# A change to a kernel

A Trainium2 kernel in raw Bass. Each change is traced through the code before it is run; then its result is given, and at the end why.

## The inputs

From the reference program:

~~~python
D_MODEL = 1024
BATCH = 1
SEQ = 512
DEPTH = 1
CHUNK = 64
SGU_BLOCK = 128
D_A = 1024
A_GROUPS = 8
A_GROUP_DIM = D_A // A_GROUPS
D_B = 1024
POOL_WINDOWS = (2, 4, 8, 16)
B_GROUPS = len(POOL_WINDOWS)
B_GROUP_DIM = D_B // B_GROUPS
D_C = 1024
CONV_WIDTH = 3
N_BRANCH = 3
SPLIT_SIZES = (D_A, D_A, D_A, D_B, D_B, D_C, D_C, D_C, D_C, N_BRANCH * D_MODEL)
N_IN = sum(SPLIT_SIZES)
SPLIT_OFFSETS = tuple(int(o) for o in np.cumsum(SPLIT_SIZES)[:-1])
RMS_EPS = 1e-6
LN_EPS = 1e-5
DEPTH_2 = 2
N_EVEN = (DEPTH_2 + 1) // 2
N_ODD = DEPTH_2 // 2
EPS = 1e-6
W_A = 1024
S5_GROUP = 16
S5_GROUPS = W_A // S5_GROUP
S5_STATE = 64
S5_DT_MIN = 1e-3
S5_DT_MAX = 1e-1
W_B = 1024
CONV_K = 31
EV_INNER = W_A + W_B
EV_IN = 2 * W_A + 3 * W_B
GLA_HEADS = 4
GLA_DV = 2048
GLA_DK = GLA_DV // 2
GLA_HK = GLA_DK // GLA_HEADS
GLA_HV = GLA_DV // GLA_HEADS
GLA_LOWRANK = 16
GLA_TAU = 16.0
GLA_CHUNK = 64
OD_IN = 2 * GLA_DK + 2 * GLA_DV + GLA_LOWRANK
_drawn_inputs = setup_inputs
def setup_inputs(seed=0):
    out = dict(first_inputs(seed))
    for name, value in second_inputs(seed + 1).items():
        if name != "x":
            out[name + "_2"] = value
    return out
def setup_inputs(seed=0):
    import zlib
    import numpy as np
    out = dict(_drawn_inputs(seed))
    spreads = {}
    factors = {'sgu_ln_g': 4.017,
     'sgu_ln_b': 8.0,
     'sgu_b': 3.22,
     'pool_b': 8.0,
     'conv_b': 8.0,
     's5_lambda_re_2': 200.0,
     's5_b_glu_2': 8.0,
     'conv_ln_b_2': 3.204,
     's5_lambda_im_2': 28.376,
     's5_log_dt_2': 30.528,
     's5_b_re_2': 38.88,
     's5_b_im_2': 39.656,
     's5_c_re_2': 39.024,
     's5_c_im_2': 38.84}
    for name, (base, spread) in spreads.items():
        noise = np.random.default_rng([zlib.crc32(name.encode()), seed]).standard_normal(out[name].shape)
        drawn = base * np.exp(spread * noise) if base else spread * noise
        out[name] = __import__('jax').numpy.asarray(drawn.astype(out[name].dtype))
    for name, factor in factors.items():
        out[name] = (out[name] * factor).astype(out[name].dtype)
    return out
~~~

## The kernel

This version passes the check below. Parts that the changes do not touch are left out, as marked.

~~~python
from contextlib import ExitStack
import numpy as np
import concourse.bass as bass
from concourse import mybir
F32 = mybir.dt.float32
F32R = mybir.dt.float32r
U32 = mybir.dt.uint32
ALU = mybir.AluOpType
ACT = mybir.ActivationFunctionType
P = 128
SEQ = 512
D = 1024
KT = D // P
TT = SEQ // P
NC = 512
RING = 4
# ... lines 17 to 20 left out
CONV_K = 31
# ... lines 22 to 34 left out
LOWRANK = 16
# ... lines 36 to 47 left out
JOBS = []
def _add(name, chunks=0, side=0, a=0, d=0, lo=None):
# ... lines 50 to 123 left out
    i = NAMES.index(name)
    return _sum(4, i) + (k if k else JOBS[i][4])
UNITS = [j[0] for j in JOBS if j[1]]
N_STATIC = _sum(1, len(JOBS))
# ... lines 128 to 134 stand in the diff
    return h * HEAD_CHUNKS + (N_STATIC + 4)
def loaded(h, at, last=False):
    before = 16 * (N_STATIC // RING) + 32
    return h * 80 + before + {V_AT: 16, R_AT: 32, QK_AT: 48 if last else 64, QK_AT + 4: 80}[at]
W_IN = {n: i * D for i, n in enumerate(
    ["a_u", "a_v", "a_z", "b_p", "b_z", "c_h", "c_b", "c_c", "c_z", "g0", "g1", "g2"])}
EV_IN = {n: i * D for i, n in enumerate(["a_in", "a_z2", "b_val", "b_gate", "b_z2"])}
class Order:
    def __init__(self, eng, sem):
        self.eng, self.sem, self.n, self.base = eng, sem, 0, 0
    def inc(self, instruction):
        instruction.then_inc(self.sem, 1)
        self.n += 1
        return self.n
    def wait(self, n=None):
        self.eng.wait_ge(self.sem, self.base + (self.n if n is None else n))
def three_branch_s5_gla_kernel(nc, a, out):
    ctx = ExitStack()
    with ctx:
        def sem(name):
            return ctx.enter_context(nc.semaphore(name))
# ... lines 156 to 166 left out
        ctx.enter_context(nc.sbuf_tensor("arena", [P, (region.top - nc.sbuf_base + 3) // 4], F32))
        def put(name, where, shape, dt=F32, skip=0):
            return nc.alloc_sbuf_tensor_at(name, [P, *shape], dt, offset=at[where] + skip, align_bytes=4)
        WR = put("WR", "WR", [RING, 2, NC])
        WH = put("WH", "WH", [RING, 2, NC], F32R)
        WL = put("WL", "WL", [RING, 2, NC], F32R)
        HH = put("HH", "HH", [KT, SEQ], F32R)
        HL = put("HL", "HL", [KT, SEQ], F32R)
        YH = put("YH", "YH", [KT, SEQ], F32R)
        YL = put("YL", "YL", [KT, SEQ], F32R)
        ident = put("ident", "ident", [P])
        PRM = put("PRM", "PRM", [8 * N_VEC])
        TMP = put("TMP", "TMP", [2, NC])
# ... lines 180 to 205 left out
        LS = put("LS", "R6", [20, PAIRS], skip=1536)
# ... lines 207 to 209 left out
        MJ = put("MJ", "SMALL", [4], skip=192)
        MJ8 = put("MJ8", "SMALL", [2, 4], skip=208)
        ST1 = put("ST1", "SMALL", [2, PAIRS])
        ST2 = put("ST2", "PRM", [2, PAIRS])
# ... lines 214 to 220 stand in the diff
        WT = [put("WT_re", "R3", [PAIRS, P]), put("WT_im", "R5", [PAIRS, P])]
        VT = [put("VT_0", "R3", [2, PAIRS // 2, P]), put("VT_1", "HL", [2, PAIRS // 2, P])]
        T6 = [put("T6_0", "R5", [PAIRS // 2, P], skip=8192), put("T6_1", "R6", [PAIRS // 2, P])]
        X1 = put("X1", "R3", [TT, D])
# ... lines 225 to 227 left out
        XN2 = put("XN2", "R5", [TT, D])
        MU = put("MU", "R6", [SEQ])
        RS = put("RS", "R6", [SEQ])
        ONES = put("ONES", "R6", [P], skip=2048)
        GLUV = put("GLUV", "R6", [2, NC], skip=4096)
        GATEV = put("GATEV", "R4", [2, NC])
        SQ = put("SQ", "R3", [KT, SEQ])
        TAB = put("TAB", "R6", [2, PAIRS, SEG_CH])
        LAM64 = put("LAM64", "R6", [3, PAIRS], skip=4096)
        Q0 = put("Q0", "R6", [2, PAIRS, SEG_CH // 2], skip=4608)
# ... lines 238 to 241 left out
        S = put("S", "YH", [2, PAIRS, NCH])
        YT = put("YT", "HH", [T4, D])
        YO = put("YO", "R2", [TT, D])
        YO2 = put("YO2", "R2", [TT, D])
# ... lines 246 to 249 left out
        LWH = put("LWH", "R4", [KT, P], F32R)
        LWL = put("LWL", "R4", [KT, P], F32R, skip=4096)
# ... lines 252 to 262 left out
        LR = put("LR", "TMP", [SEQ])
# ... lines 264 to 271 left out
        PS = ctx.enter_context(nc.psum_tensor("PS", [P, 8, NC], F32))
        def bank(name, m):
            return PS[:, 4 * (NAMES.index(name) % 2) + m, :]
# ... lines 275 to 278 left out
        w_loaded = [sem(f"w_loaded{i}") for i in range(RING)]
        w_hi, w_lo, weights_used = sem("w_hi"), sem("w_lo"), sem("weights_used")
        banks_act, banks_dve, side_done = sem("banks_act"), sem("banks_dve"), sem("side_done")
        act_seq, dve_seq, pool_seq = sem("act_seq"), sem("dve_seq"), sem("pool_seq")
        h_hi, h_lo, y_hi, y_lo = sem("h_hi"), sem("h_lo"), sem("y_hi"), sem("y_lo")
        x_in, prm_in, lam_in, c_in, b_in, sg_in, ln_in, d_in, bs_in = (sem(n) for n in (
            "x_in_unused", "prm_in", "lam_in", "c_in", "b_in", "sg_in", "ln_in", "d_in", "bs_in"))
        pw_in, x_again, frow_in, wt_in, vt_in, t6_in, x1_out, x1_in, prow0_in = (sem(n) for n in (
            "pw_in", "x_again", "frow_in", "wt_in", "vt_in", "t6_in", "x1_out", "x1_in", "prow0_in"))
        s5_out, zeros_out = sem("s5_out"), sem("zeros_out")
        x_in = [sem(f"x_in{t}") for t in range(TT)]
        zeroed, lagged, tiles_done = sem("zeroed"), sem("lagged"), sem("tiles_done")
        consts = sem("consts")
        sq0, std0, xn0 = sem("sq0"), sem("std0"), sem("xn0")
        v_std, v_done = sem("v_std"), sem("v_done")
        m_acc, sq_used, ke_done = sem("m_acc"), sem("sq_used"), sem("ke_done")
        lam_exp, lam_ang, lam_sin, lam_den, lam_rec = (sem(n) for n in (
            "lam_exp", "lam_ang", "lam_sin", "lam_den", "lam_rec"))
        pool_g, pool_w, pool_t = sem("pool_g"), sem("pool_w"), sem("pool_t")
        pool_rep = sem("pool_rep")
        sgw_masked = sem("sgw_masked")
        tmp_free = sem("tmp_free")
        ya_ready, d_ready, yb_ready, pads = sem("ya_ready"), sem("d_ready"), sem("yb_ready"), sem("pads")
        cpads = sem("cpads")
        x1_done, xn1, sq1, std1, sq2, std2 = (sem(n) for n in (
            "x1_done", "xn1", "sq1", "std1", "sq2", "std2"))
        states, conv_done = sem("states"), sem("conv_done")
        carried, states_fixed = sem("carried"), sem("states_fixed")
        ya_final, z_cent, z_sq, z_norm, z_act, ones_in = (sem(n) for n in (
            "ya_final", "z_cent", "z_sq", "z_norm", "z_act", "ones_in"))
        sq3, std3, x2_done, sq4, std4, xn2 = (sem(n) for n in ("sq3", "std3", "x2_done", "sq4", "std4", "xn2"))
        lw_in, lw_zero, lw_hi, lw_lo, gla_consts = (sem(n) for n in (
            "lw_in", "lw_zero", "lw_hi", "lw_lo", "gla_consts"))
        gu_in = sem("gu_in")
        e_abs, g_scan, e_q, e_ke, e_d, dec_in, qd_done, kx_done, qx_done = (sem(n) for n in (
            "e_abs", "g_scan", "e_q", "e_ke", "e_d", "dec_in", "qd_done", "kx_done", "qx_done"))
        lr_out, g_out, kt_out, sc_out, d_out, o_out, ot_out = (sem(n) for n in (
            "lr_out", "g_out", "kt_out", "sc_out", "d_out", "o_out", "ot_out"))
        qk_copied, v_copied, r_copied, kt_copied = (sem(n) for n in (
            "qk_copied", "v_copied", "r_copied", "kt_copied"))
        g_read, ats_copied, on_done, y2_add = (sem(n) for n in (
# ... lines 320 to 325 stand in the diff
            return PRM[:, c:c + n]
        def tokens(dram):
            return dram.rearrange("(t p) d -> p t d", p=P)
        def correction(b, ri, q, slot):
            seg = S[:, :, FB * b:FB * b + FB, :].rearrange("p r g (s j) -> p r g s j", j=SEG_CH)
            shape = [P, FB, SEG - 1, SEG_CH - 1]
            return (FIX[:, slot], seg[:, ri, :, 1:SEG, 0:SEG_CH - 1],
                    TAB[:, q, FB * b:FB * b + FB, 0:SEG_CH - 1].unsqueeze(2).to_broadcast(shape),
                    seg[:, ri ^ q, :, 0:SEG - 1, SEG_CH - 1:SEG_CH].to_broadcast(shape),
                    ALU.subtract if (ri, q) == (0, 1) else ALU.add)
        x_d = tokens(a["x"][0])
        ctx.enter_context(nc.allow_non_contiguous_dma(reason="small S5 tables, loaded once"))
        block = ctx.enter_context(nc.Block())
        @block.sync
        def _(sp):
# ... lines 341 to 358 left out
            def chunk(n, src, first=False):
                slot = n % RING
                if n >= RING:
                    sp.wait_ge(w_lo, n - RING + 1)
                sp.dma_start(WR[:, slot, :, :], src.rearrange("(k p) n -> p k n", p=P)).then_inc(w_loaded[slot], 16)
# ... lines 364 to 369 left out
            def unit(name, src, col0):
                for q in range(4):
                    chunk(chunks_before(name) + q, src[q * 2 * P:(q + 1) * 2 * P, col0:col0 + NC])
            def section(name, src, col0, rows=D):
                n0 = chunks_before(name + ".0")
                per = rows // (2 * P)
                if n0 < RING:
                    for u in range(2):
                        if u:
                            c_tables()
                        for q in range(per):
                            chunk(n0 + u * per + q, src[q * 2 * P:(q + 1) * 2 * P, col0 + u * NC:col0 + (u + 1) * NC])
                    return
                with sp.Fori(0, 2) as u:
                    for q in range(per):
                        slot = q % RING
                        sp.wait_ge(w_lo, u * per + (n0 + q - RING + 1))
                        sp.dma_start(WR[:, slot, :, :],
                                     src[q * 2 * P:(q + 1) * 2 * P, bass.ds(u * NC + col0, NC)]
# ... lines 389 to 401 stand in the diff
            halves_out(d_g[:, 0], lambda h: GRE[h, :, 1:5, :].rearrange("p r t q -> p r (t q)"), s5_out)
            halves_out(d_g[:, 1], lambda h: GNI[h, :, 1:5, :].rearrange("p r t q -> p r (t q)"), s5_out)
            sp.wait_ge(banks_act, act_after("w_t.3"))
# ... lines 405 to 407 left out
            section("b_p", w_in, W_IN["b_p"])
# ... lines 409 to 414 left out
            section("b_z", w_in, W_IN["b_z"])
            section("g1", w_in, W_IN["g1"])
# ... lines 417 to 433 left out
            sp.wait_ge(zeros_out, 16 * 10)
# ... lines 435 to 454 left out
            sp.wait_ge(weights_used, used_after("b_z2.1"))
# ... lines 456 to 460 left out
            sp.dma_start(X1[:, :, :], tokens(d_x1)).then_inc(x1_in, 16)
            sp.wait_ge(ya_final, 8)
            sp.dma_start(LWR[:, :, :], a["od_w_in_2"][0][:, 6 * D:6 * D + LOWRANK].rearrange("(k p) n -> p k n", p=P)).then_inc(lw_in, 16)
            section("pw", a["conv_w_pw_2"][0], 0)
            section("ev_b", ev_out[D:2 * D, :], 0)
            sp.wait_ge(weights_used, used_after("pw.1"))
            sp.dma_start(PROW0[:, :], a["norm_post_2"][0:1, :].broadcast_to([P, D])).then_inc(prow0_in, 16)
            od_in, od_out = a["od_w_in_2"][0], a["od_w_out_2"][0]
            def head_chunk(n, j, pieces):
                sp.wait_ge(w_lo, n + (j - RING + 1))
                for c0, width, src in pieces:
                    sp.dma_start(WR[:, j % RING, :, c0:c0 + width],
                                 src.rearrange("(k p) n -> p k n", p=P)).then_inc(w_loaded[j % RING], 16)
# ... lines 474 to 478 left out
            def gu_rows(h):
                sp.dma_start(GU[0:LOWRANK, :], a["gla_w_gate_up_2"][0][:, bass.ds(h * HK, HK)]).then_inc(gu_in, 16)
                sp.dma_start(GU[LOWRANK:LOWRANK + 1, :], a["gla_b_gate_2"][0:1, bass.ds(h * HK, HK)]).then_inc(gu_in, 16)
# ... lines 482 to 507 left out
        def _(pool):
# ... lines 509 to 610 left out
            pool.memset(MJ8[:, 0, 1:2], 0.0).then_inc(pool_g, 1)
# ... lines 612 to 633 left out
            pool.wait_ge(weights_used, used_after("w_c.1"))
# ... lines 635 to 654 left out
            pool.wait_ge(banks_act, act_after("s5_z.3"))
# ... lines 656 to 704 left out
            seq.inc(pool.memset(LR[0:32, :], 1.0))
            seq.wait()
            seq.inc(pool.affine_select(out=CMASK[:, :], in_=CMASK[:, :], compare_op=ALU.is_ge, fill=0.0, base=0,
                                       pattern=[[1, P]], channel_multiplier=-1))
# ... lines 709 to 716 stand in the diff
            state = {"chunk": 0, "hi": 0}
            lam = LS
            act.dma_start(lam[:, 0, :], a["s5_lambda_re_2"][0].rearrange("(r g) n -> (g n) r", g=2)).then_inc(lam_in, 16)
            act.dma_start(lam[:, 1, :], a["s5_lambda_im_2"][0].rearrange("(r g) n -> (g n) r", g=2)).then_inc(lam_in, 16)
# ... lines 721 to 723 left out
            def split(count=4):
                for n in range(state["chunk"], min(state["chunk"] + count, N_STATIC)):
                    act.wait_ge(w_loaded[n % RING], 16 * (n // RING + 1))
                    if n >= RING:
                        act.wait_ge(weights_used, n - RING + 1)
                    act.activation(WH[:, n % RING, :, :], WR[:, n % RING, :, :], ACT.Copy).then_inc(w_hi, 1)
                state["chunk"] = min(state["chunk"] + count, N_STATIC)
            def rms_tile(x, t, junk, sq, std):
                act.activation(junk, x, ACT.Square, accum_out=STAT[:, 0, t:t + 1]).then_inc(sq, 1)
                act.wait_ge(sq, t + 1)
                act.activation(STAT[:, 1, t:t + 1], STAT[:, 0, t:t + 1], ACT.Sqrt, scale=1.0 / D, bias=EPS[:, 0:1]).then_inc(std, 1)
            def turned(job, kt0, vec, before=None):
# ... lines 736 to 741 stand in the diff
                for m, o in enumerate(outs):
                    if waits:
                        waits(m)
                    extra = {k: v(m) for k, v in kw.items()}
                    act.activation(o, bank(job, m), func, **extra).then_inc(inc, 1)
            def via_tmp(job, func, to=TMP, **kw):
                act.wait_ge(weights_used, used_after(job))
                for m in range(4):
# ... lines 750 to 752 left out
                    act.activation(to[:, state["hi"] % 2, :], bank(job, m), func, **extra).then_inc(banks_act, 1)
                    state["hi"] += 1
            def y_halves(ready, count, src, kts):
                for kt in kts:
                    act.wait_ge(ready, count(kt))
                    act.activation(YH[:, kt, :], src(kt), ACT.Copy).then_inc(y_hi, 1)
# ... lines 759 to 763 left out
            for i, n in enumerate((116, 128, 120)):
                act.activation(PRM[:, 128 * i:128 * i + n], bank("params", i)[:, 0:n], ACT.Copy).then_inc(banks_act, 1)
            act.wait_ge(banks_act, act_after("params"))
# ... lines 767 to 788 left out
            act.activation(GRE[:, :, 0, :], bank("c_t", 0).rearrange("p (r q) -> p r q", q=S5_GROUP), ACT.Copy).then_inc(banks_act, 1)
            act.activation(GNI[:, :, 0, :], bank("c_t", 1).rearrange("p (r q) -> p r q", q=S5_GROUP), ACT.Copy,
                           scale=-1.0).then_inc(banks_act, 1)
            split()
            evac("a_u.0", [U[:, m, :] for m in range(4)], ACT.Gelu_apprx_tanh)
            split()
            evac("a_u.1", [U[:, 4 + m, :] for m in range(4)], ACT.Gelu_apprx_tanh)
# ... lines 796 to 801 stand in the diff
            act.wait_ge(pool_t, 1)
            for i in range(4):
                act.wait_ge(side_done, side_after(f"w_t.{i}"))
                for ri in range(2):
                    act.activation(WTS[0:64, ri, 8 * i:8 * i + 8, :],
                                   bank(f"w_t.{i}", 2 * ri)[0:64, :].rearrange("p (r n) -> p r n", r=8),
                                   ACT.Copy).then_inc(banks_act, 1)
            for m in range(2):
                if not m:
                    act.wait_ge(side_done, side_after("sgu_t"))
                act.activation(SGWT[:, 4 * m:4 * m + 4, :], bank("sgu_t", m).rearrange("p (g i) -> p g i", g=4),
                               ACT.Copy).then_inc(banks_act, 1)
# ... lines 814 to 818 left out
            for i in range(2):
# ... lines 820 to 822 left out
                for m in range(4):
                    half, r0 = slice(64 * (m % 2), 64 * (m % 2) + 64), 8 * (m // 2)
                    act.activation(KS[half, r0:r0 + 8, :, :], bank(f"k.{i}", m)[half, :].rearrange("p (r l q) -> p r l q", r=8, l=T4),
                                   ACT.Copy).then_inc(banks_act, 1)
# ... lines 827 to 840 left out
            act.wait_ge(weights_used, used_after("w_a.1"))
# ... lines 842 to 864 left out
            act.wait_ge(weights_used, used_after("w_b.1"))
# ... lines 866 to 872 left out
            act.wait_ge(weights_used, used_after("c_z.1"))
            for u in range(2):
                for kt in range(4 * u, 4 * u + 4):
                    act.wait_ge(m_acc, 8 + kt + 1)
                    act.activation(HH[:, kt, :], M[:, kt, :], ACT.Copy).then_inc(h_hi, 1)
                split()
            act.wait_ge(h_lo, 16)
# ... lines 880 to 895 left out
            for u in range(2):
                split()
                act.wait_ge(weights_used, used_after(f"a_in.{u}"))
                if u == 0:
                    act.wait_ge(tmp_free, 20)
                for j in range(T4):
                    act.activation(AS[:, u, :, j, :], bank(f"a_in.{u}", j).rearrange("p (g q) -> p g q", q=S5_GROUP),
                                   ACT.Copy).then_inc(banks_act, 1)
# ... lines 904 to 906 left out
            for i in range(4):
                act.wait_ge(side_done, side_after(f"s5_z.{i}"))
                for m in range(4):
                    r0 = 8 * i + 4 * (m % 2)
                    act.activation(S[:, m // 2, r0:r0 + 4, 1:NCH],
                                   bank(f"s5_z.{i}", m).rearrange("p (r c) -> p r c", c=NCH)[:, :, 0:NCH - 1],
                                   ACT.Copy).then_inc(banks_act, 1)
# ... lines 914 to 928 left out
            for i in range(2):
                act.wait_ge(side_done, side_after(f"s5_y.{i}"))
                for m in range(4):
                    kt = 4 * i + m
                    dst = YT[:, :, kt * P:(kt + 1) * P].rearrange("c t (x q) -> c x t q", q=S5_GROUP)
                    act.activation(dst, bank(f"s5_y.{i}", m).rearrange("p (x t q) -> p x t q", x=8, t=T4),
                                   ACT.Gelu_apprx_tanh).then_inc(banks_act, 1)
            for i in range(2):
                for m in range(4):
                    act.wait_ge(side_done, side_after(f"y_t.{i}", m + 1))
                    act.activation(YH[:, 4 * i + m, :].rearrange("p (c t) -> p t c", t=T4),
                                   bank(f"y_t.{i}", m).rearrange("p (t c) -> p t c", t=T4), ACT.Copy).then_inc(y_hi, 1)
            def ya_halves(kts):
                for kt in kts:
                    act.wait_ge(ya_final, kt + 1)
                    act.activation(HH[:, kt, :], YA[:, kt, :], ACT.Copy).then_inc(h_hi, 1)
# ... lines 945 to 954 left out
            act.wait_ge(h_lo, 32)
            evac("ev_a.0", [YO[:, m, 0:NC] for m in range(4)], ACT.Copy)
            act.wait_ge(sq_used, KT)
            act.activation(RS[:, :], bank("var", 0), ACT.Sqrt, bias=EPS[:, 0:1]).then_inc(banks_act, 1)
            for kt in range(KT):
                act.wait_ge(z_norm, kt + 1)
                act.activation(CP[:, kt, CPAD:], CP[:, kt, CPAD:], ACT.Silu, scale=col("ln_g2", kt),
                               bias=col("ln_b2", kt)).then_inc(z_act, 1)
                act.wait_ge(z_act, kt + 1)
                act.activation(YH[:, kt, :], CP[:, kt, CPAD:], ACT.Copy).then_inc(y_hi, 1)
            split()
            evac("ev_a.1", [YO[:, m, NC:D] for m in range(4)], ACT.Copy)
            split()
            for u in range(2):
                if u:
                    split()
                for m in range(4):
                    kt = 4 * u + m
                    act.wait_ge(banks_dve, dve_after(f"pw.{u}", m + 1))
# ... lines 974 to 1004 stand in the diff
                seq.base, seq.n = h * HSEQ_ACT, 0
                hsplit(n, V_AT, 4, loaded(h, V_AT))
                act.wait_ge(g_out, h + 1)
                for m in range(2):
                    seq.inc(act.activation(ET[:, m, :], B[m], ACT.Abs))
# ... lines 1010 to 1021 left out
                act.wait_ge(g_scan, h * 2 + 2)
                act.wait_ge(ke_done, h + 1)
                act.activation(ET[:, :, :], KX[:, :, :], ACT.Exp, scale=1.0 / GLA_TAU).then_inc(e_d, 1)
                hsplit(n, R_AT, 4, loaded(h, R_AT))
# ... lines 1026 to 1032 stand in the diff
                act.wait_ge(kt_out, h + 1)
# ... lines 1034 to 1039 stand in the diff
                act.wait_ge(o_sq, h * 4 + 4)
                act.activation(STAT[:, 1, :], STAT[:, 0, :], ACT.Sqrt, scale=1.0 / HV, bias=EPS[:, 0:1]).then_inc(o_std, 1)
                if not last:
                    hsplit(n, out_at(last), 2, loaded(h, out_at(last)))
                for m in range(4):
                    act.wait_ge(o_f, h * 4 + (m + 1))
                    act.activation(OH[:, m, :], RR[:, m, :], ACT.Copy).then_inc(o_hi, 1)
                if not last:
                    qk_out(n + 12, B)
                    hsplit(n, out_at(last) + 2, 2, loaded(h, out_at(last)))
# ... lines 1050 to 1052 left out
            for t in range(TT):
                act.wait_ge(y2_add, 8 * HEADS + 4 + t + 1)
                rms_tile(YO2[:, t, :], t, XN2[:, t, :], sq5, std5)
        @block.vector
        def _(dve):
            seq = Order(dve, dve_seq)
            state = {"chunk": 0, "via": 0}
            def split(count=4):
                for n in range(state["chunk"], min(state["chunk"] + count, N_STATIC)):
                    s = n % RING
                    dve.wait_ge(w_hi, n + 1)
                    dve.tensor_tensor(WL[:, s, :, :], WR[:, s, :, :], WH[:, s, :, :].bitcast(F32),
                                      ALU.subtract).then_inc(w_lo, 1)
                state["chunk"] = min(state["chunk"] + count, N_STATIC)
            def done(job):
                dve.wait_ge(weights_used if job in UNITS else side_done,
                            used_after(job) if job in UNITS else side_after(job))
            def tile_done(job, t, n0):
                if t < TT - 1:
                    dve.wait_ge(tiles_done, n0 + t + 1)
                else:
                    dve.wait_ge(weights_used, used_after(job))
            def rstd_tile(t):
                seq.inc(dve.reciprocal(STAT[:, 3, t:t + 1], STAT[:, 1, t:t + 1]))
                seq.wait()
            def rstd(k):
                seq.inc(dve.reciprocal(STAT[:, 3, :], STAT[:, k, :]))
                seq.wait()
            def turned(job, kt0, vec, version):
                for m in range(4):
                    kt = kt0 + m
# ... lines 1084 to 1089 stand in the diff
                    dve.tensor_tensor(YL[:, kt, :], src(kt), YH[:, kt, :].bitcast(F32), ALU.subtract).then_inc(y_lo, 1)
            def h_low(version, src, kts):
                for kt in kts:
                    dve.wait_ge(h_hi, 8 * version + kt + 1)
                    dve.tensor_tensor(HL[:, kt, :], src(kt), HH[:, kt, :].bitcast(F32), ALU.subtract).then_inc(h_lo, 1)
            def times_tmp(dsts, src=TMP):
                for i, (job, m, d) in enumerate(dsts):
                    dve.wait_ge(banks_act, act_after(job, m + 1))
                    dve.tensor_tensor(d, d, src[:, state["via"] % 2, :], ALU.mult).then_inc(tmp_free, 1)
                    state["via"] += 1
            for t in range(TT):
                dve.wait_ge(std0, t + 1)
                rstd_tile(t)
                dve.tensor_scalar(XN0[:, t, :], X[:, t, :], STAT[:, 3, t:t + 1], None, ALU.mult).then_inc(xn0, 1)
            dve.wait_ge(banks_act, act_after("params"))
# ... lines 1105 to 1108 left out
            dve.wait_ge(lam_den, 1)
            dve.reciprocal(LS[:, 18, :], LS[:, 17, :]).then_inc(lam_rec, 1)
            split()
            split()
# ... lines 1113 to 1120 stand in the diff
                dve.bn_aggr(BNA[:, t, :], BNS[:, t, :, :]).then_inc(v_std, 1)
            split()
            dve.wait_ge(v_std, 5)
            rstd(2)
            dve.wait_ge(ln_in, 32)
            n = [seq.inc(dve.tensor_scalar(V[:, t, :], V[:, t, :], BNA[:, t, 0:1], STAT[:, 3, t:t + 1],
                                           ALU.subtract, ALU.mult)) for t in range(TT)]
# ... lines 1128 to 1146 left out
            for i in range(2):
                dve.wait_ge(banks_act, act_after(f"k.{i}"))
# ... lines 1149 to 1161 left out
            def sgu_out(i):
                done(f"sgu.{i}")
                for m in range(4):
# ... lines 1165 to 1169 left out
                    dve.tensor_tensor(U[:, g, :], U[:, g, :], TMP[:, m % 2, :], ALU.mult).then_inc(ya_ready, 1)
# ... lines 1171 to 1178 left out
            def windows(k):
                w = POOL_WINDOWS[k]
                for kt in (2 * k, 2 * k + 1):
                    dve.wait_ge(banks_act, act_after(f"b_p.{kt // 4}", kt % 4 + 1))
# ... lines 1183 to 1317 left out
            def convolve(n):
                for kt, k, s in todo[conv["i"]:conv["i"] + n]:
# ... lines 1320 to 1324 left out
                    else:
                        seq.wait(conv[s])
                        last = k == CONV_K - 1
# ... lines 1328 to 1366 left out
            for i in range(2):
                for m in range(4):
# ... lines 1369 to 1372 left out
                    dve.tensor_tensor(YL[:, kt, :].rearrange("p (c t) -> p t c", t=T4), src,
                                      YH[:, kt, :].bitcast(F32).rearrange("p (c t) -> p t c", t=T4), ALU.subtract).then_inc(y_lo, 1)
# ... lines 1375 to 1379 left out
            for u in range(2):
# ... lines 1381 to 1384 left out
                for m in range(4):
                    dve.wait_ge(tmp_free, 24 + 4 * u + m + 1)
                    kt = 4 * u + m
                    if kt == 0:
                        dve.wait_ge(banks_act, act_after("a_z2.1"))
# ... lines 1390 to 1395 left out
            for kt in range(KT):
                dve.tensor_tensor(CP[:, kt, CPAD:], CP[:, kt, CPAD:], MU[:, :], ALU.subtract).then_inc(z_cent, 1)
            split()
            dve.wait_ge(banks_act, act_after("var"))
# ... lines 1400 to 1407 left out
            for u in range(2):
# ... lines 1409 to 1411 left out
                if u == 0:
                    dve.wait_ge(banks_act, act_after("b_z2.1"))
# ... lines 1414 to 1420 left out
            dve.memset(LWH[:, :, :].bitcast(F32), 0.0).then_inc(lw_zero, 1)
            dve.memset(LWL[:, :, :].bitcast(F32), 0.0).then_inc(lw_zero, 1)
            dve.wait_ge(banks_act, act_after("ev_a.1"))
            done("ev_b.0")
            for t in range(TT):
# ... lines 1426 to 1455 stand in the diff
                return v.rearrange("p k (t c i) -> p k t c i", c=2, i=CHUNK)
            def head(h, last):
                n = head_base(h)
                seq.base, seq.n = h * HSEQ_DVE + seq0, 0
                hsplit(n, V_AT + 2, 2)
                for m in range(2):
                    dve.wait_ge(e_abs, h * 2 + (m + 1))
                    dve.scalar_tensor_tensor(ET[:, m, :], B[m], 0.0, ET[:, m, :], ALU.min, ALU.subtract).then_inc(g_read, 1)
# ... lines 1464 to 1467 left out
                dve.wait_ge(qk_copied, h * 4 + 4)
# ... lines 1469 to 1473 left out
                dve.tensor_tensor(KX[:, :, :].rearrange("p k (c t) -> p (k c) t", t=CHUNK),
                                  b4[:, :, CHUNK - 1:CHUNK].to_broadcast([P, 2 * GCH, CHUNK]), b4, ALU.subtract).then_inc(g_scan, 1)
# ... lines 1476 to 1505 left out
                for t in range(TT):
                    dve.copy_predicated(ATS[:, t, :], CMASK[:, :].bitcast(U32), A[2][:, t * P:(t + 1) * P]).then_inc(ats_copied, 1)
                dve.wait_ge(ats_copied, h * 5 + 4)
                dve.tensor_copy(ATS[0:CHUNK, :, CHUNK:P],
                                A[3][0:CHUNK, 0:TT * CHUNK].rearrange("p (t i) -> p t i", i=CHUNK)).then_inc(ats_copied, 1)
# ... lines 1511 to 1523 left out
                seq.inc(dve.reciprocal(STAT[:, 3, :], STAT[:, 1, :]))
                seq.wait()
                for m in range(TT):
                    dve.tensor_scalar(ON[:, m, :], A[m], STAT[:, 3, m:m + 1], None, ALU.mult).then_inc(on_done, 1)
                if not last:
                    hsplit(n, out_at(last), 2)
                dve.wait_ge(rr_in, h * 4 + 4)
                for m in range(4):
                    dve.wait_ge(ot_out, h * 4 + (m + 1))
                    dve.tensor_tensor(RR[:, m, :], A[m], RR[:, m, :], ALU.mult).then_inc(o_f, 1)
                for m in range(4):
                    dve.wait_ge(o_hi, h * 4 + (m + 1))
# ... lines 1536 to 1541 stand in the diff
                        hsplit(n, HEAD_CHUNKS + V_AT, 2)
                    dve.wait_ge(weights_used, n + (out_at(last) + 2 * (u + 1)))
                    for t in range(TT):
                        dve.tensor_tensor(YO2[:, t, u * NC:(u + 1) * NC], (B, A)[u][t], YO2[:, t, u * NC:(u + 1) * NC],
                                          ALU.add).then_inc(y2_add, 1)
                assert seq.n == HSEQ_DVE
# ... lines 1548 to 1550 left out
            seq.base, seq.n = 0, seq0 + HEADS * HSEQ_DVE
            dve.wait_ge(prow1_in, 16)
            for t in range(TT):
                dve.wait_ge(std5, t + 1)
                rstd_tile(t)
                seq.inc(dve.scalar_tensor_tensor(YO2[:, t, :], YO2[:, t, :], STAT[:, 3, t:t + 1], PROW1[:, :], ALU.mult, ALU.mult))
                seq.wait()
                dve.tensor_tensor(YO2[:, t, :], X1[:, t, :], YO2[:, t, :], ALU.add).then_inc(fin, 1)
        @block.tensor
        def _(pe):
            state = {"n": 0}
            def free(name, skip=True):
                i = NAMES.index(name)
                if i < 2:
                    return
                prev = JOBS[i - 2]
                if _sum(3, i - 1):
                    pe.wait_ge(banks_act, _sum(3, i - 1))
                if _sum(4, i - 1):
                    pe.wait_ge(banks_dve, _sum(4, i - 1))
                if prev[5]:
                    pe.wait_ge(h_lo if prev[5][0] == "h" else y_lo, prev[5][1])
            halves = ((0, 0), (0, 1), (1, 0))
            def unit(n0, out_banks, acts, kt_ready, rows, tok=None, slot0=0, per=4, chunks=None, bank_ready=None,
                     by_tile=False):
                if by_tile:
                    for m in range(4):
                        for q in range(4):
                            if m == 0:
                                pe.wait_ge(w_lo, n0 + (q + 1))
                            for kk in range(2):
                                kt = 2 * q + kk
                                if m == 0:
                                    kt_ready(kt)
                                for i, (wi, ai) in enumerate(halves):
                                    mm = pe.matmul(out_banks[m], tok(acts(kt)[ai], m), (WH, WL)[wi][:, q, kk, :],
                                                   start=(kt == 0 and i == 0), stop=(kt == KT - 1 and i == 2))
                            if m == 3:
                                mm.then_inc(weights_used, 1)
                            elif q == 3:
                                mm.then_inc(tiles_done, 1)
                    return
                for q in chunks or range(per):
                    s = (slot0 + q) % RING
                    pe.wait_ge(w_lo, n0 + (q + 1))
                    for kk in range(2):
                        kt = 2 * q + kk
                        kt_ready(kt)
                        for m in range(4):
                            if bank_ready and kt == 0:
                                bank_ready(m)
                            for i, (wi, ai) in enumerate(halves):
                                w, x = (WH, WL)[wi], acts(kt)[ai]
                                if rows:
                                    st, mv = tok(x, m), w[:, s, kk, :]
                                else:
                                    st, mv = w[:, s, kk, m * P:(m + 1) * P], x
                                mm = pe.matmul(out_banks[m], st, mv, start=(kt == 0 and i == 0), stop=(kt == 2 * per - 1 and i == 2))
                    mm.then_inc(weights_used, 1)
# ... lines 1610 to 1615 left out
            def ready(s, version):
                return lambda kt: pe.wait_ge(s, 8 * version + min(kt, 7) + 1)
            H, Y = acts_of(HH, HL), acts_of(YH, YL)
            def section(name, acts, r, rows=False, tok=tile, per=4, units=(0, 1), by_tile=False):
                for u in units:
                    job = f"{name}.{u}"
                    free(job)
                    unit(chunks_before(job), [bank(job, m) for m in range(4)], acts, r if u == 0 else (lambda kt: None),
                         rows, tok, per=per, by_tile=by_tile and u == 1)
            def run(names, acts, r):
# ... lines 1626 to 1632 left out
                for p in prev:
                    if p:
                        pe.wait_ge(h_lo if p[0] == "h" else y_lo, p[1])
                with pe.Fori(0, len(names)) as s:
                    for u in range(2):
                        if need[u][0]:
                            pe.wait_ge(banks_act, s * da + need[u][0])
# ... lines 1640 to 1702 left out
            for i in range(2):
                free(f"sgu.{i}")
                if i == 0:
                    pe.wait_ge(banks_act, act_after("sgu_t"))
# ... lines 1707 to 1740 left out
            for u in range(2):
                pe.wait_ge(banks_act, act_after(f"a_in.{u}"))
# ... lines 1743 to 1750 left out
            for i in range(4):
                free(f"s5_z.{i}")
                pe.wait_ge(banks_act, act_after("s5_t.0" if i < 2 else "s5_t.1"))
# ... lines 1754 to 1775 left out
            for i in range(2):
                pe.wait_ge(banks_act, act_after("s5_y.1"))
                turn(f"y_t.{i}", [[(YT[:, t, (4 * i + m) * P:(4 * i + m + 1) * P], None) for t in range(T4)] for m in range(4)])
            section("glu", Y, ready(y_lo, 3))
            pe.wait_ge(ones_in, 1)
            pe.wait_ge(conv_done, 8)
            free("mean")
# ... lines 1783 to 1785 left out
            section("ev_a", H, ready(h_lo, 3), rows=True, units=(0,))
            free("var")
            for kt in range(KT):
                pe.wait_ge(z_sq, kt + 1)
                mm = pe.matmul(bank("var", 0), ONES[:, :], SQ[:, kt, :], start=(kt == 0), stop=(kt == KT - 1))
                mm.then_inc(sq_used, 1)
            section("ev_a", H, ready(h_lo, 3), rows=True, units=(1,))
            section("pw", Y, ready(y_lo, 4))
# ... lines 1794 to 1815 stand in the diff
                pe.wait_ge(qk_copied, h * 4 + 4)
                unit(n + V_AT, A, H, nowait, True, tile, bank_ready=lambda m: pe.wait_ge(y2_add, h * 8 + (4 + m + 1)))
                pe.wait_ge(g_read, h * 2 + 2)
                unit(n + R_AT, B, H, nowait, False)
                pe.wait_ge(v_copied, h * 4 + 4)
                pe.wait_ge(kx_done, h + 1)
                for t in range(TT):
                    for k in range(2):
                        mm = pe.transpose(A[t // 2][:, ((t % 2) * 2 + k) * P:((t % 2) * 2 + k + 1) * P],
                                          KX[:, k, t * P:(t + 1) * P], ident[:, :])
                mm.then_inc(kt_out, 1)
                for t in range(TT):
                    for k in range(2):
                        pe.matmul(A[2][:, t * P:(t + 1) * P], KE[:, k, t * P:(t + 1) * P], QD[:, k, t * P:(t + 1) * P],
                                  start=(k == 0), stop=(k == 1))
                for t in range(TT):
                    for k in range(2):
                        mm = pe.matmul(A[3][0:CHUNK, t * CHUNK:(t + 1) * CHUNK], KD1[:, k, t, :],
# ... lines 1834 to 1857 left out
                if not last:
                    pe.wait_ge(st_done, h * HST + HST)
                    unit(n + QK_AT, B, H, nowait, False, chunks=(0, 1))
# ... lines 1861 to 1865 left out
                if not last:
                    unit(n + QK_AT, B, H, nowait, False, chunks=(2, 3))
                O = acts_of(OH, OL)
                o_ready = lambda kt: pe.wait_ge(o_lo, h * 4 + (kt + 1))
                free_b = None if last else lambda m: pe.wait_ge(qk_copied, h * 4 + (4 + m + 1))
# ... lines 1871 to 1874 left out
                unit(n + (out_at(last) + 2), A, O, nowait, True, tile, slot0=2, per=2)
# ... lines 1876 to 1893 left out
~~~

## The check

Each version is built for the chip and then run in the instruction-level simulator with its race detector on. The run must end, and the outputs must be finite and agree with the reference within bounds. A version can fail by a data race, a semaphore race, a deadlock, NaN or inf, wrong values, a read of memory that it has not written, or a refusal by the build. The simulator fills memory that was never written with NaN and refuses most reads of bytes that still belong to an earlier tile. The race detector takes semaphore waits and drains, with what follows from them, as order. Queue order serves between TensorE's matmuls and transposes, except in the row-tile case below; on another engine it does not order a compute instruction's write after an earlier compute instruction's read, whatever the distance. It also counts as data races, when nothing orders them, two engines on one PSUM bank and 32-partition quadrant, reads included; two matmuls from different row tiles of one tiling mode into one bank and quadrant; and two Pool instructions in which different Q7 cores both read or both write the same 16 partitions, the cores being counted from each operand's start partition. A wait on an engine's compute instruction covers its earlier compute instructions. Most reads of SBUF or PSUM bytes last written under another tensor's name are refused, padding included.

## Change 1, to the kernel above

~~~diff
--- before.py
+++ after.py
@@ -128,7 +128,7 @@
 HEAD_CHUNKS = 16
 V_AT, R_AT, QK_AT = 0, 4, 8
 HST = 5
-HSEQ_ACT, HSEQ_DVE = 4, 12
+HSEQ_ACT, HSEQ_DVE = 6, 12
 def out_at(last):
     return QK_AT if last else QK_AT + 4
 def head_base(h):
@@ -214,7 +214,7 @@
         STAT = put("STAT", "SMALL", [4, 4], skip=272)
         BNA = put("BNA", "SMALL", [4, 2], skip=336)
         EPS = put("EPS", "SMALL", [2], skip=368)
-        BNS = put("BNS", "TMP", [TT, 2, 6])
+        BNS = put("BNS", "R6", [TT, 2, 6])
         CP = put("CP", "R1", [KT, CPAD + SEQ])
         UT = put("UT", "R2", [PAIRS, NCH])
         YA = put("YA", "R2", [KT, SEQ])
@@ -320,6 +320,7 @@
             "g_read", "ats_copied", "on_done", "y2_add"))
         o_sq, o_std, o_f, o_hi, o_lo, rr_in, st_done = (sem(n) for n in (
             "o_sq", "o_std", "o_f", "o_hi", "o_lo", "rr_in", "st_done"))
+        y2_zero = sem("y2_zero")
         sq5, std5, fin, fin_out, prow1_in = sem("sq5"), sem("std5"), sem("fin"), sem("fin_out"), sem("prow1_in")
         def col(name, kt, n=1):
             c = 8 * VEC[name] + kt
@@ -389,13 +390,13 @@
                                      .rearrange("(k p) n -> p k n", p=P)).then_inc(w_loaded[slot], 16)
             w_in, ev_in = a["w_in"][0], a["ev_w_in_2"][0]
             section("a_v", w_in, W_IN["a_v"])
+            section("a_u", w_in, W_IN["a_u"])
             sp.wait_ge(zeroed, 1)
             for m in (d_wt[:, 0], d_wt[:, 1], d_g[:, 0], d_g[:, 1], d_tm):
                 for g in range(2):
                     rows, cols = slice(64 * g, 64 * g + 64), slice(64 - 64 * g, P - 64 * g)
                     sp.dma_start(m[rows, :, cols],
                                  TMP[rows, 0, 0:64].unsqueeze(1).to_broadcast([64, PAIRS, 64])).then_inc(zeros_out, 16)
-            section("a_u", w_in, W_IN["a_u"])
             section("a_z", w_in, W_IN["a_z"])
             section("g0", w_in, W_IN["g0"])
             sp.wait_ge(pool_g, 1)
@@ -709,8 +710,9 @@
             seq.inc(pool.memset(SMASK[:, :].rearrange("p (c t) -> p c t", t=CHUNK)[:, :, 0:1], 0.0))
             seq.wait()
             pool.memset(CMASK[0:CHUNK, CHUNK:P], 0.0).then_inc(gla_consts, 1)
+            pool.memset(MJ8[:, 0, 2:3], 0.0).then_inc(y2_add, 8)
             pool.wait_ge(xn2, 4)
-            pool.memset(YO2[:, :, :], 0.0).then_inc(y2_add, 8)
+            pool.memset(YO2[:, :, :], 0.0).then_inc(y2_zero, 1)
         @block.scalar
         def _(act):
             seq = Order(act, act_seq)
@@ -736,6 +738,11 @@
                 for m in range(4):
                     act.wait_ge(side_done, side_after(job, m + 1))
                     act.activation(HH[:, kt0 + m, :], bank(job, m), ACT.Copy, scale=col(vec, kt0 + m)).then_inc(h_hi, 1)
+            def hsplit(n, j0, count, value):
+                for j in range(j0, j0 + count):
+                    act.wait_ge(w_loaded[j % RING], value)
+                    act.wait_ge(weights_used, n + (j - RING + 1))
+                    act.activation(WH[:, j % RING, :, :], WR[:, j % RING, :, :], ACT.Copy).then_inc(w_hi, 1)
             def evac(job, outs, func, waits=None, inc=banks_act, **kw):
                 act.wait_ge(weights_used if job in UNITS else side_done,
                             used_after(job) if job in UNITS else side_after(job))
@@ -796,6 +803,7 @@
             act.wait_ge(v_std, 4)
             act.activation(STAT[:, 2, :], BNA[:, :, 1], ACT.Sqrt, bias=EPS[:, 1:2]).then_inc(v_std, 1)
             split()
+            act.wait_ge(zeros_out, 16 * 10)
             via_tmp("a_z.0", ACT.Silu)
             split()
             via_tmp("a_z.1", ACT.Silu)
@@ -974,31 +982,31 @@
                     act.activation(HH[:, kt, :], BZ[:, kt, :], ACT.Copy).then_inc(h_hi, 1)
             split()
             act.wait_ge(h_lo, 40)
+            w0 = 16 * (N_STATIC // RING) + 32
             for t in range(TT):
                 act.wait_ge(banks_dve, dve_after("ev_b.1", t + 1))
                 rms_tile(YO[:, t, :], t, XN2[:, t, :], sq3, std3)
+                if t == TT - 1:
+                    hsplit(N_STATIC, 0, 1, w0)
                 act.wait_ge(x2_done, t + 1)
                 rms_tile(X1[:, t, :], t, XN2[:, t, :], sq4, std4)
+            hsplit(N_STATIC, 1, 1, w0)
             turned("u2_t.0", 0, "norm_pre1")
+            hsplit(N_STATIC, 2, 1, w0)
             turned("u2_t.1", 4, "norm_pre1")
+            hsplit(N_STATIC, 3, 1, w0)
             act.wait_ge(lw_in, 16)
             act.wait_ge(lw_zero, 2)
             act.activation(LWH[:, :, 0:LOWRANK], LWR[:, :, :], ACT.Copy).then_inc(lw_hi, 1)
             act.wait_ge(gla_consts, 1)
             act.wait_ge(lr_out, 1)
-            act.activation(LR[0:LOWRANK, :], bank("lr", 0)[0:LOWRANK, :], ACT.Copy).then_inc(banks_act, 1)
+            act.activation(LR[0:LOWRANK, :], PS[0:LOWRANK, 0, :], ACT.Copy).then_inc(banks_act, 1)
             A, B = [PS[:, m, :] for m in range(4)], [PS[:, 4 + m, :] for m in range(4)]
-            def hsplit(n, j0, count, value):
-                for j in range(j0, j0 + count):
-                    act.wait_ge(w_loaded[j % RING], value)
-                    act.wait_ge(weights_used, n + (j - RING + 1))
-                    act.activation(WH[:, j % RING, :, :], WR[:, j % RING, :, :], ACT.Copy).then_inc(w_hi, 1)
             def qk_out(n, banks):
                 act.wait_ge(weights_used, n)
                 for m in range(4):
                     act.activation(QK[:, m, :], banks[m], ACT.Copy).then_inc(qk_copied, 1)
-            hsplit(N_STATIC, 0, 4, 16 * (N_STATIC // RING) + 32)
-            qk_out(N_STATIC + 4, A)
+            qk_out(N_STATIC + 4, B)
             junk = [KE[:, 0, :], KE[:, 1, :], QD[:, 0, :], QD[:, 1, :]]
             def head(h, last):
                 n = head_base(h)
@@ -1026,7 +1034,8 @@
                 act.wait_ge(weights_used, n + 4)
                 for m in range(4):
                     act.activation(V2[:, m, :], A[m], ACT.Copy).then_inc(v_copied, 1)
-                hsplit(n, QK_AT, 4, loaded(h, QK_AT, last))
+                seq.inc(act.activation(STAT[:, 2, 0:1], EPS[:, 0:1], ACT.Silu))
+                hsplit(n, QK_AT, 3, loaded(h, QK_AT, last))
                 act.wait_ge(weights_used, n + 8)
                 for m in range(4):
                     act.activation(RR[:, m, :], B[m], ACT.Silu).then_inc(r_copied, 1)
@@ -1034,6 +1043,9 @@
                 for m in range(2):
                     act.activation(KTK[:, 2 * m:2 * m + 2, :, :].rearrange("p t k n -> p (t k n)"),
                                    A[m], ACT.Copy).then_inc(kt_copied, 1)
+                seq.wait(5)
+                seq.inc(act.activation(STAT[:, 2, 0:1], EPS[:, 0:1], ACT.Sqrt))
+                hsplit(n, QK_AT + 3, 1, loaded(h, QK_AT, last))
                 for m in range(4):
                     act.wait_ge(o_out, h * 4 + (m + 1))
                     act.activation(junk[m], A[m], ACT.Square, accum_out=STAT[:, 0, m:m + 1]).then_inc(o_sq, 1)
@@ -1084,6 +1096,12 @@
                     dve.wait_ge(h_hi, 8 * version + kt + 1)
                     dve.scalar_tensor_tensor(HL[:, kt, :], bank(job, m), col(vec, kt), HH[:, kt, :].bitcast(F32),
                                              ALU.mult, ALU.subtract).then_inc(h_lo, 1)
+            def hsplit(n, j0, count):
+                for j in range(j0, j0 + count):
+                    s = j % RING
+                    dve.wait_ge(w_hi, n + (j + 1))
+                    dve.tensor_tensor(WL[:, s, :, :], WR[:, s, :, :], WH[:, s, :, :].bitcast(F32),
+                                      ALU.subtract).then_inc(w_lo, 1)
             def y_low(version, src, kts):
                 for kt in kts:
                     dve.wait_ge(y_hi, 8 * version + kt + 1)
@@ -1113,8 +1131,6 @@
             split()
             for t in range(TT):
                 dve.wait_ge(banks_act, act_after("a_v.1", t + 1))
-                if t == 0:
-                    dve.wait_ge(zeros_out, 16 * 10)
                 for u in range(2):
                     seq.inc(dve.bn_stats(BNS[:, t, u, :], V[:, t, u * NC:(u + 1) * NC]))
                 seq.wait()
@@ -1426,30 +1442,31 @@
                 dve.tensor_tensor(YO[:, t, 0:NC], bank("ev_b.0", t), YO[:, t, 0:NC], ALU.add).then_inc(banks_dve, 1)
             dve.wait_ge(prow0_in, 16)
             dve.wait_ge(x1_in, 16)
+            def x2_norm(t):
+                dve.wait_ge(std4, t + 1)
+                rstd_tile(t)
+                dve.tensor_scalar(XN2[:, t, :], X1[:, t, :], STAT[:, 3, t:t + 1], None, ALU.mult).then_inc(xn2, 1)
             for t in range(TT):
                 tile_done("ev_b.1", t, TT - 1)
                 dve.tensor_tensor(YO[:, t, NC:D], bank("ev_b.1", t), YO[:, t, NC:D], ALU.add).then_inc(banks_dve, 1)
+                if t:
+                    x2_norm(t - 1)
                 dve.wait_ge(std3, t + 1)
                 rstd_tile(t)
                 seq.inc(dve.scalar_tensor_tensor(YO[:, t, :], YO[:, t, :], STAT[:, 3, t:t + 1], PROW0[:, :], ALU.mult, ALU.mult))
                 seq.wait()
                 dve.tensor_tensor(X1[:, t, :], X1[:, t, :], YO[:, t, :], ALU.add).then_inc(x2_done, 1)
-                dve.wait_ge(std4, t + 1)
-                rstd_tile(t)
-                dve.tensor_scalar(XN2[:, t, :], X1[:, t, :], STAT[:, 3, t:t + 1], None, ALU.mult).then_inc(xn2, 1)
+            hsplit(N_STATIC, 0, 1)
+            x2_norm(TT - 1)
+            hsplit(N_STATIC, 1, 1)
             turned("u2_t.0", 0, "norm_pre1", 5)
+            hsplit(N_STATIC, 2, 1)
             turned("u2_t.1", 4, "norm_pre1", 5)
+            hsplit(N_STATIC, 3, 1)
             dve.wait_ge(lw_hi, 1)
             dve.tensor_tensor(LWL[:, :, 0:LOWRANK], LWR[:, :, :], LWH[:, :, 0:LOWRANK].bitcast(F32), ALU.subtract).then_inc(lw_lo, 1)
             dve.wait_ge(gla_consts, 1)
             A, B = [PS[:, m, :] for m in range(4)], [PS[:, 4 + m, :] for m in range(4)]
-            def hsplit(n, j0, count):
-                for j in range(j0, j0 + count):
-                    s = j % RING
-                    dve.wait_ge(w_hi, n + (j + 1))
-                    dve.tensor_tensor(WL[:, s, :, :], WR[:, s, :, :], WH[:, s, :, :].bitcast(F32),
-                                      ALU.subtract).then_inc(w_lo, 1)
-            hsplit(N_STATIC, 0, 4)
             hsplit(head_base(0), V_AT, 2)
             seq0 = seq.n
             def chunks4(v):
@@ -1536,6 +1553,7 @@
                     dve.tensor_tensor(OL[:, m, :], RR[:, m, :], OH[:, m, :].bitcast(F32), ALU.subtract).then_inc(o_lo, 1)
                 if not last:
                     hsplit(n, out_at(last) + 2, 2)
+                dve.wait_ge(y2_zero, 1)
                 dve.wait_ge(y2_add, h * 8 + 8)
                 for u in range(2):
                     if u and not last:
@@ -1794,22 +1812,23 @@
             section("ev_b", H, ready(h_lo, 4), rows=True, by_tile=True)
             turn_tokens("u2_t.0", XN2, 0, xn2)
             turn_tokens("u2_t.1", XN2, 4, xn2)
-            free("lr")
+            A, B = [PS[:, m, :] for m in range(4)], [PS[:, 4 + m, :] for m in range(4)]
+            nowait = lambda kt: None
+            unit(N_STATIC, B, H, ready(h_lo, 5), False, chunks=(0, 1, 2))
             pe.wait_ge(lw_lo, 1)
             pe.wait_ge(h_lo, 48)
             for kt in range(KT):
                 for i, (wi, ai) in enumerate(halves):
-                    mm = pe.matmul(bank("lr", 0), (LWH, LWL)[wi][:, kt, :], (HH, HL)[ai][:, kt, :],
+                    mm = pe.matmul(A[0], (LWH, LWL)[wi][:, kt, :], (HH, HL)[ai][:, kt, :],
                                    start=(kt == 0 and i == 0), stop=(kt == KT - 1 and i == 2))
             mm.then_inc(lr_out, 1)
+            unit(N_STATIC, B, H, nowait, False, chunks=(3,))
             pe.wait_ge(banks_act, act_after("lr"))
-            A, B = [PS[:, m, :] for m in range(4)], [PS[:, 4 + m, :] for m in range(4)]
-            nowait = lambda kt: None
-            unit(N_STATIC, A, H, nowait, False)
             def head(h, last):
                 n = head_base(h)
                 pe.wait_ge(gu_in, h * 32 + 32)
                 pe.wait_ge(y2_add, h * 8 + 4)
+                pe.wait_ge(qk_copied, h * 4 + 2)
                 for m in range(2):
                     mm = pe.matmul(B[m], GU[0:LOWRANK + 1, m * P:(m + 1) * P], LR[0:LOWRANK + 1, :], start=True, stop=True)
                 mm.then_inc(g_out, 1)
~~~

### Trace

1. Inventory, in diff order.
- `HSEQ_ACT` goes from 4 to 6.
- `BNS` moves from TMP to R6 (4·2·6·4 = 192 bytes).
- Semaphore `y2_zero` is new.
- SP issues `a_u` before the ten zero DMAs out of `TMP`.
- Pool gives `y2_add` its 8 on an `MJ8` memset; the `YO2` memset increments `y2_zero`.
- ACT `hsplit` is defined earlier, and ACT waits for `zeros_out` before `via_tmp("a_z.0")`.
- The ACT tail splits the first four head chunks piecemeal, `LR` comes from `PS[0:LOWRANK, 0, :]`, and `qk_out` reads B.
- ACT `head` gains two one-element activations on `STAT[:, 2, 0:1]`, and its QK split becomes 3+1.
- DVE `hsplit` moves up, and DVE drops its `zeros_out` wait.
- DVE delays `x2_norm` by one tile and splits piecemeal.
- DVE waits for `y2_zero`.
- PE loses `free("lr")`, runs head QK chunks 0..2 into B before the low-rank product in `A[0]`, then chunk 3, and waits for `qk_copied`.

2. `HSEQ_ACT`. Two increments are added to the head: Silu, then Sqrt behind `seq.wait(5)`. With four earlier ones, Silu is number 5 and Sqrt number 6, which matches 6. Two of the earlier four are the printed Abs instructions; the others are in omitted lines, and the old constant 4 gives the total. Is `STAT[:, 2, 0:1]` still read by anyone? Its printed reader, DVE `rstd(2)`, is far earlier. The next head's Silu follows `act.wait_ge(g_scan, h * 2 + 2)`, whose chain passes through that head's Abs and so covers the previous Sqrt.

3. `BNS` in R6. It covers bytes 0..191; `LS` starts at 1536 and ends at 4096, so the two do not meet. The earlier owner of bytes 0..1535 is in omitted declarations. `bn_stats` writes `BNS` before `bn_aggr` reads it, and DVE has passed `act_after("params")` and `act_after("a_v.1", t + 1)`. No conflict can be shown from the printed lines.

4. Zero DMAs. They read `TMP` later than before. The next printed writer, `via_tmp("a_z.0")`, follows `act.wait_ge(zeros_out, 16 * 10)`. DVE's `sgu_out` writes to `TMP` need `sgu`, which needs the `sgu_t` copies; these follow that ACT wait. The `a_u` loads need only `w_lo`, and the DVE no longer waits for zeros there. No cycle appears.

5. `y2_add`. Can the early 8 let DVE add into an uncleared `YO2`? DVE has `dve.wait_ge(y2_zero, 1)` ahead of the additions. Pool clears `YO2` after `xn2` reaches 4, and the fourth `xn2` follows DVE's last read of `YO` and, through `std3` and `std4`, ACT's reads. DVE's own increments follow its wait for 8, so levels 1..8 come from Pool alone. `MJ8[:, 0, 2:3]` is a legal Pool SBUF write. It overlaps `ST1` in bytes, but stands after the seq.wait() that follows the `LR` work, long after the S5 phase; the `ST1` accesses themselves are omitted.

6. DVE tile loop. t=0: add, `std3` 1, X1 add, `x2_done` 1. t=1: the ev_b.1 add comes first, then `x2_norm(0)` waits for `std4` 1. ACT gives that after `x2_done` 1, without needing more from DVE. t=2 is alike. At t=3 ACT runs rms on YO (`std3` 4), splits chunk 0, then waits for `x2_done` 4. DVE gives `x2_done` 4 before it waits for `w_hi` N_STATIC+1. `STAT` columns t-1 and t are distinct, and so are the `XN2` tiles. No deadlock.

7. Early splits. Chunk 0 waits for `weights_used` N_STATIC-3, chunk 3 for N_STATIC. Both hold after `ev_b.1`, since `banks_dve` for tile 3 required `used_after("ev_b.1")`. WH and WL slots are free. The SP lines for these loads are partly omitted.

8. PSUM at the QK unit. The banks are fixed by `4 * (NAMES.index(name) % 2) + m`. `u2_t.0` and `u2_t.1`, issued one after the other and, by the alternation that `free` relies on, adjacent jobs, occupy opposite halves. So one of them is in B, banks 4..7. Who reads them? ACT `turned` copies `bank(job, m)` to `HH` with `h_hi`, then DVE computes `HL` from `bank(job, m)` and raises `h_lo` to 41..44 for `u2_t.0` and 45..48 for `u2_t.1`.

9. What does PE wait for before writing B? The call is `unit(N_STATIC, B, H, ready(h_lo, 5), False, chunks=(0, 1, 2))`. At q=0, kk=0 it waits for `w_lo` N_STATIC+1 and `h_lo` 8·5+0+1 = 41. Then `for m in range(4)` issues matmuls with `start=True` into B[0], B[1], B[2], B[3]; `bank_ready` is None, so no wait stands between them. The wait for 42 comes only at kt=1, after all four banks were written.

10. Case `u2_t.0` in B. At `h_lo` 41 only bank 4's readers are done. Bank 5 is still to be read by DVE for kt=1 (`h_lo` 42), bank 6 for 43, bank 7 for 44, and ACT's copies of them may also be open. PE writes banks 5..7 with no order to those reads. Case `u2_t.1` in B: none of its readers need have finished at 41; the last is at 48, so PE overwrites even untouched transposes.

11. Can another wait cover this? `w_lo` N_STATIC+1 comes from `hsplit(N_STATIC, 0, 1)`, which DVE issues before `turned("u2_t.0")`. The transposes for `u2_t.1` wait for `xn2` and, through `free`, for the job two before it, `ev_b.1`, not `u2_t.0`. The removed `free("lr")` was the wait tied to the job two before `lr`, namely `u2_t.0`. `pe.wait_ge(h_lo, 48)` now stands after chunks 0..2. So nothing closes it. The Trainium skill's PSUM page says that two engines on one bank and quadrant at once raise PSUM_COLLISION, reads included, and that the hardware does not arbitrate.

12. Remaining places. The low-rank product in `A[0]` follows `h_lo` 48, so both transposes are evacuated by then. Chunk 3 needs DVE's `hsplit(N_STATIC, 3, 1)`, ahead of `lw_lo`, so there is no cycle. Gate matmuls overwrite B[0], B[1] after `qk_copied` h·4+2, which covers exactly those two. `y2_add` h·8+4 still covers the previous head's B additions. The split of QK_AT+3 after `kt_copied` depends on where DVE takes that chunk, which is omitted.

13. Weighing. The unordered write of B while transposed activations are still being read is present on every schedule as missing order, and it comes before the head loop. Wrong values could follow, but the race detector meets the accesses first. The one reservation is the omitted job table, which would have to put both transposes in A. The forecast is a data race on PSUM.

Verdict before the run: it fails with a data race (chance of passing: 9 in 100).

### Result

The version failed with a data race.

~~~text
PsumBankConflict: PSUM bank conflict (core 0): PE WRITE(PS) and the earlier Activation READ(PS) both use PSUM bank 5, partitions 0-31, and nothing orders them: the earlier instruction is Activation instruction #545 and engine PE is only synchronized with Activation instructions through #544.
Prior Instruction I-3077 : ACT Activation wait:S[side_done]>=48 out=[dt.float32r@HH_52_set+512:[[4096, 128], [1, 512]]] in=[dt.float32@PS_set+2560:[[4096, 128], [1, 512]], 0, dt.float32@PRM_57_set+65:[[376, 128], [1, 1]], 0] func=ActivationFunctionType.Copy  update:S[h_hi]++1
Current Instruction I-11672 :  PE Matmult out=[dt.float32@PS_set+2560:[[4096, 128], [1, 512]]] in=[dt.float32r@HH_52_set:[[4096, 128], [1, 512]], dt.float32r@WH_50_set+128:[[4096, 128], [1, 128]]] start_tensor_calc=True stop_tensor_calc=False tile_size=(128, 128) tile_position=(0, 0) 
~~~

## Trying a fix

Steps 9 and 10, first case. `HH` offset 512 is kt 1, and `PS` offset 2560 is bank 5, so #545 is the copy of `u2_t.0`, m=1. PE's `h_lo` 41 covers Activation only through #544. Each bank m of B needs 41+m.

~~~diff
--- before.py
+++ after.py
@@ -1815,5 +1815,6 @@
             A, B = [PS[:, m, :] for m in range(4)], [PS[:, 4 + m, :] for m in range(4)]
             nowait = lambda kt: None
-            unit(N_STATIC, B, H, ready(h_lo, 5), False, chunks=(0, 1, 2))
+            unit(N_STATIC, B, H, ready(h_lo, 5), False, chunks=(0, 1, 2),
+                 bank_ready=lambda m: pe.wait_ge(h_lo, 8 * 5 + m + 1))
             pe.wait_ge(lw_lo, 1)
             pe.wait_ge(h_lo, 48)
~~~

Before the first matmul into B[m], PE now waits for `h_lo` 41+m. That is DVE's read of the same bank, and DVE's own `h_hi` wait puts ACT's copy before it. DVE reaches 44 without needing this unit, and both transpose jobs are already issued, so no cycle arises. What remains is a second fault hidden behind the first, chiefly the left-out users of `R6` under `BNS` and DVE's place for chunk QK_AT+3. Chance of passing: 82 in 100.

The patched version passed the check.

The patched version passed, in the simulator only and not on a chip. The patch cures the fault: each first write to a bank of B now follows that bank's last reader. It adds no more order than that and keeps the change whole. It gives up the overlap of kt 1..3 with the evacuation of `u2_t.0`, since kt 0 ends after `h_lo` 44; kt 4 and 5 still step with `u2_t.1`.

## Why change 1 failed

The rule that decides, in the check and on the Trainium skill's PSUM page, is that two engines on one bank and quadrant need order, reads included. Before the change the QK unit went to A, and `pe.wait_ge(h_lo, 48)` stood before its first matmul. By that page a run on a chip could raise PSUM_COLLISION and get wrong data where the accesses meet in time, and the missing order also lets PE overwrite transposes before they are read.

The trace in hindsight. The forecast was right. Steps 9 and 11 decided it and hold: one wait for 41 stands before four banks are started, and no other wait covers them. The result settles the two cases of step 10: `u2_t.0` is the job in B, so `u2_t.1` is in A and its case does not arise. The reservation in step 13 about the omitted job table closes too. The earlier owner of the R6 bytes in step 3, the loads in step 7, the `ST1` accesses in step 5 and DVE's place for chunk QK_AT+3 in step 12 rested on left-out lines; the patched version keeps all of these and the simulator raised no fault.

To carry over. When a matmul unit is moved ahead of a full wait onto banks that are still being evacuated, check that each bank's first write is ordered after the last read of that bank's old contents. A wait stepped by contraction tile does not do this when the first tile touches all four banks.
